# A change to a kernel

A Trainium2 kernel in raw Bass. Each change is traced through the code before it is run; then its result is given, and at the end why.

## The inputs

From the reference program:

~~~python
D_MODEL = 2048
BATCH = 1
SEQ = 512
DEPTH = 2
SSM_WIDTH = D_MODEL // 2
SSM_GROUP = 16
SSM_GROUPS = SSM_WIDTH // SSM_GROUP
SSM_STATE = 64
ATTN_WIDTH = D_MODEL - SSM_WIDTH
HEAD_DIM = 64
ATTN_HEADS = ATTN_WIDTH // (2 * HEAD_DIM)
MIX_WIDTH = SSM_WIDTH + ATTN_WIDTH
IN_WIDTH = 2 * SSM_WIDTH + 4 * ATTN_WIDTH
ROPE_THETA = 10000.0
Q_BLOCK = 128
NORM_EPS = 1e-6
DT_MIN = 1e-3
DT_MAX = 1e-1
DEPTH_2 = 1
GDN_HEADS = 8
GDN_DK = 128
GDN_DV = 128
GDN_CONV = 4
GDN_CHUNK = 64
GDN_QK = GDN_HEADS * GDN_DK
GDN_V = GDN_HEADS * GDN_DV
GDN_CONV_CH = 2 * GDN_QK + GDN_V
SWA_HEADS = 16
SWA_KV_HEADS = 4
SWA_HEAD_DIM = 64
SWA_WINDOW = 128
SWA_BLOCK = 128
SWA_Q = SWA_HEADS * SWA_HEAD_DIM
SWA_KV = SWA_KV_HEADS * SWA_HEAD_DIM
REL_BUCKETS = 32
REL_MAX_DIST = 128
EPS = 1e-6
IN_SPLITS = (GDN_QK, GDN_QK, GDN_V, GDN_V, GDN_HEADS, GDN_HEADS,
             SWA_Q, SWA_KV, SWA_KV, SWA_Q, D_MODEL, D_MODEL)
IN_COLS = sum(IN_SPLITS)
_first_inputs = second_inputs
def setup_inputs(seed=0):
    out = dict(first_inputs(seed))
    for name, value in second_inputs(seed + 1).items():
        if name != "x":
            out[name + "_2"] = value
    return out
def setup_inputs(seed=0):
    import zlib
    import numpy as np
    out = dict(_drawn_inputs(seed))
    spreads = {}
    factors = {'norm_g': 8.0,
     'ssm_a_re': 64.0,
     'ssm_a_im': 59.024,
     'ssm_b_re': 64.0,
     'ssm_b_im': 64.0,
     'ssm_c_re': 64.0,
     'ssm_c_im': 64.0,
     'ssm_log_step': 64.0,
     'b_glu': 8.0,
     'lam_q1': 5.209,
     'lam_k1': 8.0,
     'lam_q2': 8.0,
     'lam_k2': 2.944,
     'sub_g': 8.0,
     'a_log_2': 3.468,
     'gdn_norm_gain_2': 3.532}
    for name, (base, spread) in spreads.items():
        noise = np.random.default_rng([zlib.crc32(name.encode()), seed]).standard_normal(out[name].shape)
        drawn = base * np.exp(spread * noise) if base else spread * noise
        out[name] = __import__('jax').numpy.asarray(drawn.astype(out[name].dtype))
    for name, factor in factors.items():
        out[name] = (out[name] * factor).astype(out[name].dtype)
    return out
~~~

## The kernel

This version passes the check below. Parts that the changes do not touch are left out, as marked.

~~~python
import math
from contextlib import ExitStack
from dataclasses import dataclass
from typing import Any, Callable
import numpy as np
import concourse.bass as bass
from concourse import mybir
F32 = mybir.dt.float32
I32 = mybir.dt.int32
ALU = mybir.AluOpType
ACT = mybir.ActivationFunctionType
AX = mybir.AxisListType.X
P = 128
D = 2048
T = 512
KT = D // P
TT = T // P
HALF = 1024
HT = HALF // P
# ... lines 20 to 22 left out
SHIFT, SCALE, GATE = range(3)
# ... lines 24 to 30 left out
GH = 8
# ... lines 32 to 34 left out
M, AD, SU = ALU.mult, ALU.add, ALU.subtract
# ... lines 36 to 71 left out
    at, n = {}, 0
    for k, v in (*parts.items(), *later.items()):
        at[k] = (n, v.shape[1])
# ... lines 75 to 79 left out
    def wait_ge(self, sem, value):
        if value > self.reached.get(id(sem), 0):
            self.reached[id(sem)] = value
            if self.e is not None:
                self.e.wait_ge(sem, value)
    def mine(self):
        return self.newest
    def then_inc(self, sem, n):
        return self
    def matmul(self, *a, **k):
        return self.e.matmul(*a, **k) if self.e else self
    def transpose(self, *a):
        return self.e.transpose(*a) if self.e else self
    def activation(self, *a, **k):
        return self.e.activation(*a, **k) if self.e else self
    def tensor_tensor(self, *a):
        return self.e.tensor_tensor(*a) if self.e else self
    def tensor_scalar(self, *a):
        return self.e.tensor_scalar(*a) if self.e else self
    def scalar_tensor_tensor(self, o, a, s, b, op0, op1):
        return self.e.scalar_tensor_tensor(out=o, in0=a, scalar=s, in1=b, op0=op0, op1=op1) if self.e else self
    def tensor_copy(self, *a):
        return self.e.tensor_copy(*a) if self.e else self
    def memset(self, *a):
        return self.e.memset(*a) if self.e else self
# ... lines 105 to 114 left out
    def dma_start(self, dst, src):
        return self.e.dma_start(dst, src, allow_slow_non_contiguous=True) if self.e else self
class Signal:
    def __init__(self, sem, owner=None):
        self.sem, self.owner, self.n, self.total, self.value = sem, owner, 0, 0, {}
    def up(self, *event):
        self.n += 1
        self.value[event] = self.n
        self.owner.newest = (self.sem, self.n)
        return self.sem, 1
    def landing(self, *event):
        self.n += 16
        self.value[event] = self.n
        return self.sem, 16
    def of(self, *event):
        return self.sem, self.value.get(event, 0)
# ... lines 131 to 135 left out
        self.where, self.before, self.tenant, self.left = {}, {}, {}, {}
    def take(self, *tile):
        i = self.open.pop(0)
        self.where[tile], self.before[tile] = i, self.tenant.get(i)
        self.tenant[i] = tile
    def give(self, *tile):
        self.open.append(self.where[tile])
    def at(self, *tile):
        return self.places[self.where[tile]]
    def leave(self, tile, pair):
        self.left.setdefault(tile, {})[id(pair[0])] = pair
    def clear(self, *tile):
        return list(self.left.get(self.before[tile], {}).values())
@dataclass
class Dense:
# ... lines 151 to 154 left out
    tokens: bool
# ... lines 156 to 159 left out
    @property
    def kb(self):
# ... lines 162 to 168 stand in the diff
        acc += per
        while alive and acc >= 1:
            acc -= 1
            if next(filler, "done") == "done":
                alive = False
    for _ in filler:
        pass
def run_all(g):
    for _ in g:
        pass
def build(nc, d, out, at, ncols):
    ctx = ExitStack()
    with ctx:
        pe, dve, act, pool, sp = (Program() for _ in range(5))
# ... lines 183 to 187 left out
        def sb(name, shape, c, dt=F32):
            return c.enter_context(nc.sbuf_tensor(name, shape, dt))
# ... lines 190 to 197 left out
        convw, hp = sb("convw", [P, 4, 24], ctx), sb("headp", [P, 2, GH], ctx)
# ... lines 199 to 210 left out
        for l in range(2):
# ... lines 212 to 233 left out
            m["wT"] = [sb(f"wT{l}{b}", [P, TT, T], att) for b in range(2)]
# ... lines 235 to 238 left out
        two = ExitStack()
        const_two = sb("const_two", [P, ncols - split], two)
# ... lines 241 to 247 stand in the diff
        band, k2, q2 = sb("band", [P, 16, 256], two), sb("k2", [P, 2, T], two), sb("q2", [P, 2, T], two)
        two.close()
        mixed_mem = ExitStack()
        mixed = sb("mixed", [P, KT, T], mixed_mem)
        mixed_mem.close()
        bank_ap = [ctx.enter_context(nc.psum_tensor(f"bank{i}", [P, 512], F32)) for i in range(8)]
        banks = aux = Room(bank_ap)
        aslots = Room(spare)
        wslots, mslots = Room([wring[:, i, :, :] for i in range(4)]), Room([mring[:, i, :, :] for i in range(3)])
        temps = Room([tring[:, i, :] for i in range(NTEMP)])
# ... lines 258 to 264 left out
        x_stored, out_stored = sem("x_stored"), sem("out_stored")
# ... lines 266 to 272 left out
        turned = sem("turned", pe)
# ... lines 274 to 279 left out
        d_step = sem("dve_step", dve)
# ... lines 281 to 285 left out
        taken_d = sem("taken_by_dve", dve)
# ... lines 287 to 289 left out
        delta_d = sem("delta_by_dve", dve)
        resid = sem("residual_ready", dve)
# ... lines 292 to 296 left out
        taken_a = sem("taken_by_act", act)
        ssm_a = sem("ssm_by_act", act)
        att_a = sem("attention_by_act", act)
        delta_a = sem("delta_by_act", act)
# ... lines 301 to 310 left out
        ident, eps = K("ident"), col(2)
# ... lines 312 to 315 left out
        plan = []
        def do(*step):
            plan.append(step)
        behind, carried, following = [], [0.0, 0.0], []
        def carry():
            carried[1] += carried[0]
            while behind and carried[1] >= 1:
                carried[1] -= 1
                if next(behind[0], "done") == "done":
                    behind.pop(0)
        def finish_behind(left):
            while len(behind) > left:
                if next(behind[0], "done") == "done":
                    behind.pop(0)
        def follow(more):
            for gen in list(following):
                if next(gen, "done") == "done":
                    following.remove(gen)
            if more is not None:
                next(more)
                following.append(more)
        def settle():
            while following:
                follow(None)
                yield
# ... lines 341 to 343 left out
        def dense(job, after=None):
            jid = len(jobs)
            jobs.append(job)
            for b in blocks_of(jid):
                wslots.take(*b)
                do("load", *b)
            for j in range(job.tiles):
                banks.take(jid, j)
                for q in range(job.kt // 4):
                    do("mm", jid, j, q)
                    if q < job.kt // 4 - 1:
                        follow(None)
                        carry()
                        yield
                do(job.use, jid, j, *job.args)
                banks.give(jid, j)
                follow(after(j) if after else None)
                carry()
                yield
            for b in blocks_of(jid):
                wslots.give(*b)
# ... lines 365 to 377 left out
        def step_group(ids, q, after=None):
# ... lines 379 to 398 left out
        def modulation(m):
# ... lines 400 to 413 left out
            blocks = list(range(first_ * P, last_ * P, 512))
# ... lines 415 to 551 left out
        def layer_dense(l, w, n0, use, *args, tokens=None, n=256):
            rhs, ready = h_tiles(l)
            if tokens == "steps":
                rhs = lambda k, s: hTs[l][:, k, s:T:STEPS]
            elif tokens:
                rhs = lambda k, j: hTs[l][:, k, j * P:(j + 1) * P]
            return Dense(w, KT, n0, n, tokens is not None, rhs, ready, use, (l, *args))
# ... lines 559 to 574 left out
        def dense_zs(l, h0):
            job = layer_dense(l, d["w_in"][l], HALF + h0 * P, "save_zs", h0)
# ... lines 577 to 663 left out
        def pair_products(l, h0):
            c0 = h0 * P
            for which in range(2):
                job = layer_dense(l, d["w_in"][l], (2 + which) * HALF + c0, "rotate", h0, which)
# ... lines 668 to 728 left out
        def glu(l):
            wg = d["w_glu"][l]
            def y_dense(n0, use):
                return Dense(wg, HT, n0, 256, False, lambda k: xTs[l][:, HT + k, :], lambda k: [ssm_d.of("yT", l, k)], use, (l, n0 % HALF // P))
            for n0 in range(0, HALF, 256):
# ... lines 734 to 736 left out
                yield from dense(y_dense(HALF + n0, "glu_gate"))
                yield from dense(y_dense(n0, "glu_out"))
# ... lines 739 to 744 stand in the diff
                    temps.take("old", l, n0 // P + j)
                    do("old_fetch", l, n0 // P + j)
# ... lines 747 to 753 stand in the diff
        def block_one(l):
            beside = beside_states(l)
# ... lines 756 to 796 left out
        OFF, o_ = {}, 0
# ... lines 798 to 801 left out
        w_two = d["w_in_2"][0]
        def make_band():
            for h in range(16):
                aux.take("band", h)
                temps.take("band", h)
                do("band", h)
                aux.give("band", h)
                temps.give("band", h)
                yield
# ... lines 811 to 825 stand in the diff
                    temps.take("conv", h0, which, j)
                yield from dense(conv_job(h0, which), lambda j: conv_unit(h0, which, j))
            yield from dense(layer_dense(2, w_two, OFF["za"] + h0 * P, "keep_za2", h0))
            yield from settle()
        def delta(h):
# ... lines 831 to 835 left out
            bank("d_beta")
            bank("d_kk")
            bank("d_kq")
            do("d_qd", h)
            yield
            bank("d_kturn")
# ... lines 842 to 847 stand in the diff
                aux.give("d_lo", h, n)
                yield
# ... lines 850 to 888 left out
        def kv_products():
            def after(j):
                def unit():
                    yield from root_of("k", j)
                    do("k_unit", j)
                    temps.give("ks", j)
                    temps.give("root", "k", j)
# ... lines 896 to 901 left out
        def swa_products(kv):
            def after(j):
                def unit():
                    yield from root_of("q", kv, j)
                    do("q_unit", kv, j)
                    temps.give("qs", kv, j)
                    temps.give("root", "q", kv, j)
# ... lines 909 to 914 left out
        def window(kv):
# ... lines 916 to 922 left out
            def values(hp_, n):
# ... lines 924 to 986 left out
        for which in range(2):
            for j in range(2):
                temps.take("conv", 0, which, j)
        do("raw_clear")
        for q in range(4):
            run_all(step_group(group, q, lambda jid, j: conv_unit(0, group.index(jid), j)))
# ... lines 993 to 999 stand in the diff
        do("gate_sums")
        aux.give("gate_sums")
        for h0 in range(2, GH, 2):
            interleave(delta_pair(h0 - 2), beside_delta(h0), 48 / 32)
        interleave(delta_pair(GH - 2), branch_gates(4), 1)
        do("fence", "delta")
        do("band_fetch")
        run_all(kv_products())
        run_all(swa_products(0))
        for kv in range(1, 4):
            interleave(window(kv - 1), beside_window(kv), 24 / 16)
# ... lines 1011 to 1024 stand in the diff
        def fence_of(program):
            def fence(*name):
                fences.setdefault(name, {})[id(program)] = program.mine()
            return fence
        def job_slot(jid, k):
            job = jobs[jid]
# ... lines 1031 to 1054 left out
        J = [slice(j * P, (j + 1) * P) for j in range(TT)]
        def tensor():
            def room(pairs):
                for p in pairs:
                    pe.wait_ge(*p)
            def mm(jid, j, q):
                job, bank = jobs[jid], banks.at(jid, j)
                if q == 0:
                    room(banks.clear(jid, j))
                for k in range(4 * q, 4 * q + 4):
                    k0 = k // job.kb * job.kb
                    pe.wait_ge(*w_in[wslots.where[jid, k0]].of(jid, k0))
                    room(job.ready(k))
                    blk = job_slot(jid, k)
# ... lines 1069 to 1075 stand in the diff
                    elif closes:
                        i.then_inc(*w_used.up(jid, k0))
                    if closes:
                        wslots.leave((jid, k0), pe.mine())
            def vec_turn():
# ... lines 1081 to 1087 left out
                pe.transpose(bank[:, 277:373], v[0:96, 384:512], ident[0:96, 0:96]).then_inc(*turned.up("vec"))
                temps.leave(("vrow",), pe.mine())
            def x_turn(j, k0):
# ... lines 1091 to 1096 left out
                i.then_inc(*turned.up("x", j, k0))
            def ada_turn(m, n0):
                acc, bank = temps.at("acc", m, n0), aux.at("mod", m)
# ... lines 1100 to 1117 left out
            def first_turn(j):
                bank, acc, row = aux.at("mod", 0), temps.at("acc", 0, j), temps.at("arow", j)
# ... lines 1120 to 1234 left out
            def w_turn(l, h, i):
# ... lines 1236 to 1240 left out
                t.then_inc(*turned.up("w", l, h, i))
                temps.leave(("e", l, h, i, 0), pe.mine())
            def values(l, h):
# ... lines 1244 to 1246 left out
                pe.wait_ge(*taken_d.of("v", l, h // 2 * 2, TT - 1))
                for kt in range(TT):
                    t = pe.matmul(bank[:, kt * P:T], lay[l]["v"][b][:, kt, hh * P:(hh + 1) * P], lay[l]["wT"][hh][:, kt, kt * P:T],
                                  start=kt == 0, stop=kt == TT - 1)
                t.then_inc(*valued.up(l, h))
            def band_(h):
                room(aux.clear("band", h))
                pe.wait_ge(*two_in.all())
# ... lines 1255 to 1260 stand in the diff
                pe.wait_ge(*delta_d.of("g"))
                pe.wait_ge(*const_two_in.all())
                for j in range(TT):
                    i = pe.matmul(bank[:, GH * j:GH * (j + 1)], K("tri"), gates[:, 0, j, :], start=True, stop=True)
# ... lines 1265 to 1269 left out
            def d_decay(h):
                bank = aux.at("d_decay", h)
                room(aux.clear("d_decay", h))
                pe.wait_ge(*delta_d.of("gates"))
# ... lines 1274 to 1276 left out
            def d_beta(h):
# ... lines 1278 to 1282 left out
            def d_kk(h):
                bank, (_, k, _) = aux.at("d_kk", h), qkv_of(h)
                room(aux.clear("d_kk", h))
                for w in range(2):
                    pe.wait_ge(*delta_d.of("unit", h // 2 * 2, w, 1))
                pe.wait_ge(*taken_a.of("conv_v", h // 2 * 2, 1))
# ... lines 1289 to 1316 left out
            def d_lo(h, n):
# ... lines 1318 to 1337 left out
            def d_w(h):
# ... lines 1339 to 1353 left out
            def d_step(h, c):
# ... lines 1355 to 1364 left out
                if c < NCH - 1:
                    bank = aux.at("d_s", h, c)
                    room(aux.clear("d_s", h, c))
                    pe.matmul(bank[:, 0:P], dq(h, KD)[rows, J[j]], dq(h, VN)[rows, J[j]], start=True, stop=True).then_inc(
# ... lines 1369 to 1380 left out
            def p_turn(hp_, n):
# ... lines 1382 to 1386 left out
                t.then_inc(*turned.up("p", hp_, n))
# ... lines 1388 to 1398 left out
                t.then_inc(*valued.up("w", hp_, n))
                temps.leave(("pT", hp_, n), pe.mine())
# ... lines 1401 to 1414 stand in the diff
                if kind in steps:
# ... lines 1416 to 1421 left out
        def vector():
            def room(pairs):
                for p in pairs:
                    dve.wait_ge(*p)
            def own():
                dve.wait_ge(*dve.mine())
            def tt(o, a, b, op):
                own()
                dve.tensor_tensor(o, a, b, op).then_inc(*d_step.up())
            def ts(o, a, s1, s2, op0, op1=None):
                own()
                (dve.tensor_scalar(o, a, s1, s2, op0, op1) if op1 else dve.tensor_scalar(o, a, s1, None, op0)).then_inc(*d_step.up())
            def stt(o, a, s, b, op0, op1):
                own()
                dve.scalar_tensor_tensor(o, a, s, b, op0, op1).then_inc(*d_step.up())
# ... lines 1437 to 1464 left out
                dve.tensor_copy(convw[:, :, :], bank[:, 277:373].rearrange("p (i c) -> p i c", i=4)).then_inc(*vec_ready.up("conv"))
# ... lines 1466 to 1485 left out
            def ada_sum(m, n0, k):
                acc, wv, c = temps.at("acc", m, n0), mslots.at("ada", m, n0, k)[:, 0, :], cact[:, int(m == 3), k:k + 1]
# ... lines 1488 to 1496 left out
            def first_sum(j, k0):
                acc, place = temps.at("acc", 0, j), aslots.at("first", SCALE, j, k0)
# ... lines 1499 to 1551 left out
            def sum_square(name, l, n):
                acc = temps.at("sum" + name, l)
# ... lines 1554 to 1791 left out
            def values(l, h):
                dve.wait_ge(*valued.of(l, h))
                room(temps.clear("raw", l, h))
                dve.tensor_copy(temps.at("raw", l, h), aux.at("val", l, h)[:, :]).then_inc(*att_d.up("raw", l, h))
# ... lines 1796 to 1809 left out
            def glu_gate(jid, j, l, n):
                s, z = temps.at("glu", l, n + j), temps.at("z", l, n + j)
                dve.wait_ge(*temp_in[temps.where["z", l, n + j]].of("z", l, n + j))
                dve.wait_ge(*taken_a.of("glu", l, n + j))
                dve.tensor_tensor(s, s, z, M).then_inc(*taken_d.up("glu", l, n + j))
                temps.leave(("z", l, n + j), dve.mine())
            def glu_out(jid, j, l, n):
# ... lines 1817 to 1819 left out
                dve.wait_ge(*taken_d.of("glu", l, n))
                dve.wait_ge(*ssm_d.of("yT", l, NK - 1))
                dve.scalar_tensor_tensor(xTs[l][:, n, :], banks.at(jid, j)[:, :], vcol("b_glu", l, n), s, AD, M).then_inc(
# ... lines 1823 to 1825 left out
            def residual(jid, j, l, n):
# ... lines 1827 to 1831 left out
                dve.scalar_tensor_tensor(hTs[l][:, n, :], banks.at(jid, j)[:, :], mod[:, l, 32 + n:33 + n], old, M, AD).then_inc(
                    *resid.up(l, n))
                banks.leave((jid, j), dve.mine())
                temps.leave(("old", l, n), dve.mine())
            def band_(h):
                dve.wait_ge(*scored.of("band", h))
                room(temps.clear("band", h))
                dve.wait_ge(*const_two_in.all())
# ... lines 1840 to 1851 stand in the diff
                own()
                dve.tensor_tensor(x2, x2, x1, ALU.min).then_inc(*delta_d.up("soft"))
                dve.wait_ge(*delta_a.of("soft"))
                ts(x3, x2, 2.0, None, AD)
                own()
                dve.reciprocal(x3, x3).then_inc(*d_step.up())
# ... lines 1858 to 1865 left out
                dve.wait_ge(*delta_a.of("a_log"))
                own()
                dve.scalar_tensor_tensor(g_, g_, -1.0, hp[:, 0, :].unsqueeze(1).broadcast_to([P, TT, GH]), M, M).then_inc(
                    *delta_d.up("g"))
            def gate_sums():
# ... lines 1871 to 1873 left out
                dve.tensor_copy(cum, bank[:, 0:TT * GH].rearrange("p (j h) -> p j h", j=TT)).then_inc(*delta_d.up("cum"))
                dve.wait_ge(*delta_full.of("tot"))
                dve.tensor_copy(tot, bank[:, 64:64 + TT * GH].rearrange("p (j h) -> p j h", j=TT)).then_inc(*delta_d.up("tot"))
                aux.leave(("gate_sums",), dve.mine())
                own()
                dve.tensor_tensor(kde, tot, cum, SU).then_inc(*delta_d.up("kde"))
                dve.wait_ge(*delta_a.of("kde"))
# ... lines 1881 to 1896 stand in the diff
                        dve.wait_ge(*delta_full.of("vturn", h))
                        dve.wait_ge(*delta_g.of("qd", h))
                else:
                    room(passed("h2"))
            def unit(h0, which, j):
                dst, acc, r = qkv2[(h0 // 2) % 2][:, 2 * which + j, :], temps.at("conv", h0, which, j), temps.at("root", "unit", h0, which, j)
                qkv_left(h0)
                dve.wait_ge(*root_ready.of("unit", h0, which, j))
                dve.scalar_tensor_tensor(dst, acc, P ** -0.5 if which == 0 else 1.0, r, M, M).then_inc(*delta_d.up("unit", h0, which, j))
                temps.leave(("conv", h0, which, j), dve.mine())
                temps.leave(("root", "unit", h0, which, j), dve.mine())
# ... lines 1908 to 1919 left out
            def d_decay(h):
# ... lines 1921 to 1923 left out
                for j in range(TT):
                    dve.tensor_scalar(dec[:, J[j]], bank[:, J[j]], gates[:, 2, j, h:h + 1], 0.0, SU, ALU.min).then_inc(
                        *delta_d.up("dec_part", h, j))
                dve.wait_ge(*delta_a.of("dec", h))
                dve.tensor_tensor(four(dec), four(dec), tri4, M).then_inc(*delta_d.up("dec", h))
            def d_beta(h):
# ... lines 1930 to 1934 left out
            def d_kk(h):
                dve.wait_ge(*delta_full.of("kk", h))
                own()
                dve.tensor_tensor(dq(h, LT), dq(h, LT), aux.at("d_kk", h)[:, :], M).then_inc(*delta_d.up("LT", h))
# ... lines 1939 to 1969 left out
            def d_lo(h, n):
# ... lines 1971 to 2049 left out
            def w_soften(hp_, n):
# ... lines 2051 to 2062 left out
                dve.reciprocal(st[:, 8:10], st[:, 6:8]).then_inc(*d_step.up())
# ... lines 2064 to 2067 left out
            def p_values(hp_, n):
                bank = aux.at("p_val", hp_, n)
                dve.wait_ge(*valued.of("w", hp_, n))
                dve.wait_ge(*taken_a.of("zb", hp_))
# ... lines 2072 to 2075 left out
            def mix_first(jid, j, n):
# ... lines 2077 to 2081 left out
                dve.tensor_tensor(mixed[:, n, :], banks.at(jid, j)[:, :], g, M).then_inc(*taken_d.up("first", n))
                banks.leave((jid, j), dve.mine())
                temps.leave(("old_ga", n), dve.mine())
            def mix_second(jid, j, n):
# ... lines 2086 to 2089 left out
                dve.tensor_tensor(s, banks.at(jid, j)[:, :], s, M).then_inc(*d_step.up())
                banks.leave((jid, j), dve.mine())
                own()
# ... lines 2093 to 2101 stand in the diff
            steps = dict(vec_turn=vec_turn, x_turn=x_turn, first_sum=first_sum, first_out=first_out, sum_square=sum_square,
                         norm_roots=norm_roots, norm_scale=norm_scale, norm_final=norm_final, prm_turn=prm_turn, rope=rope, ada_sum=ada_sum, ada_out=ada_out, norm_square=norm_square, norm_root=norm_root,
                         keep_u=keep_u, c_turn=c_turn, ssm_params=ssm_params, c_power=c_power,
# ... lines 2105 to 2111 stand in the diff
                         mix_second=mix_second, o_turn=o_turn, fence=fence_of(dve))
            steps["lambda"] = lambda_
            dve.memset(ones[:, :], 1.0).then_inc(*d_ones.up())
            for kind, *a in plan:
                if kind in steps:
                    steps[kind](*a)
        def scalar():
            def room(pairs):
                for p in pairs:
                    act.wait_ge(*p)
            def own():
                act.wait_ge(*act.mine())
            def vec_fetch():
                v = temps.at("vrow")
                def rows(at_, n, name, c0=0, width=P):
                    act.dma_start(v[at_[0]:at_[0] + n, P * at_[1] + c0:P * at_[1] + c0 + width],
                                  bass.AP(d[name].tensor, 0, [[width, n], [1, width]])).then_inc(*vec_in.landing())
# ... lines 2129 to 2342 left out
            def w_turn(l, h, i):
# ... lines 2344 to 2347 left out
                act.wait_ge(*turned.of("w", l, h, i))
                act.activation(wT[:, 0:i + 1, i * P:(i + 1) * P], aux.at("w_turn", l, h, i)[:, 0:L].rearrange("p (k t) -> p k t", k=i + 1),
                               ACT.Copy).then_inc(*att_a.up("wT", l, h, i))
                aux.leave(("w_turn", l, h, i), act.mine())
            def glu_gate(jid, j, l, n):
# ... lines 2353 to 2355 left out
                act.activation(temps.at("glu", l, n), banks.at(jid, j)[:, :], ACT.Sigmoid, bias=vcol("b_glu", l, 8 + n)).then_inc(
                    *taken_a.up("glu", l, n))
                banks.leave((jid, j), act.mine())
            def two_constants():
                room(passed("h2"))
# ... lines 2361 to 2368 stand in the diff
                act.wait_ge(*delta_d.of("soft"))
                act.activation(gates[:, 8, :, :], gates[:, 8, :, :], ACT.Exp).then_inc(*delta_a.up("soft"))
            def gate_sums():
                act.wait_ge(*delta_d.of("kde"))
                act.activation(gates[:, 4, :, :], gates[:, 2, :, :], ACT.Exp).then_inc(*a_step.up())
# ... lines 2374 to 2385 stand in the diff
                    act.activation(acc, acc, ACT.Silu).then_inc(*taken_a.up("conv", h0, which, j))
                else:
# ... lines 2388 to 2390 left out
                    act.activation(qkv2[(h0 // 2) % 2][:, 4 + j, :], acc, ACT.Silu).then_inc(*taken_a.up("conv_v", h0, j))
                    temps.leave(("conv", h0, which, j), act.mine())
            def keep_za2(jid, j, l, h0):
                act.wait_ge(*x_stored.of(2))
                swish(regions[0][:, h0 + j, :], jid, j, "za2", h0 + j)
            def d_decay(h):
                bank, dec, eg = aux.at("d_decay", h), dq(h, DEC), dq(h, EG)
                act.wait_ge(*delta_d.of("dec_part", h, TT - 1))
                act.activation(eg, bank[:, :], ACT.Exp).then_inc(*delta_a.up("eg", h))
                aux.leave(("d_decay", h), act.mine())
                act.activation(dec, dec, ACT.Exp).then_inc(*delta_a.up("dec", h))
            def d_lo(h, n):
# ... lines 2403 to 2407 left out
                act.activation(dq(h, PM), aux.at("d_lo", h, n)[:, :], ACT.Copy).then_inc(*delta_a.up("P", h, n))
                aux.leave(("d_lo", h, n), act.mine())
            def d_w(h):
                act.wait_ge(*delta_full.of("w", h))
                act.activation(dq(h, PM), aux.at("d_w", h)[:, :], ACT.Copy).then_inc(*delta_a.up("w", h))
                aux.leave(("d_w", h), act.mine())
            def keep_qk(name, jid, j, *event):
# ... lines 2415 to 2417 left out
                act.activation(s, banks.at(jid, j)[:, :], ACT.Copy).then_inc(*taken_a.up(name, *event))
# ... lines 2419 to 2426 left out
            def save_gate(jid, j, l, name, n):
# ... lines 2428 to 2430 left out
                act.activation(s, banks.at(jid, j)[:, :], ACT.Sigmoid).then_inc(*taken_a.up(name, n + j))
                banks.leave((jid, j), act.mine())
                own()
                act.dma_start(g_saved[int(name == "gb"), n + j], s).then_inc(*stored(name, n + j).landing(name, n + j))
# ... lines 2435 to 2443 left out
            def p_turn(hp_, n):
                W2 = 2 * (P if n == 0 else 256)
                room(temps.clear("pT", hp_, n))
                act.wait_ge(*turned.of("p", hp_, n))
                act.activation(temps.at("pT", hp_, n)[:, 0:W2], aux.at("p_turn", hp_, n)[:, 0:W2], ACT.Copy).then_inc(
# ... lines 2449 to 2457 stand in the diff
            steps = dict(rope=rope, norm_square=norm_square, norm_root=norm_root, x_store=x_store, norm_shift=norm_shift, norm_roots=norm_roots,
                         vec_fetch=vec_fetch, vec_turn=vec_turn, x_turn=x_turn, first_keep=first_keep, sum_square=sum_square,
# ... lines 2460 to 2466 stand in the diff
            for kind, *a in plan:
                if kind in steps:
                    steps[kind](*a)
        def gpsimd():
            def room(pairs):
                for p in pairs:
                    pool.wait_ge(*p)
            def own():
                if pool.mine():
                    pool.wait_ge(*pool.mine())
# ... lines 2477 to 2560 left out
            def band_(h):
# ... lines 2562 to 2583 left out
        def sync():
            def room(pairs):
                for p in pairs:
                    sp.wait_ge(*p)
            def temp_load(key, src):
                i = temps.where[key]
                sp.dma_start(temps.at(*key), src).then_inc(*temp_in[i].landing(*key))
            def load(jid, k0):
                job = jobs[jid]
                room(wslots.clear(jid, k0))
                sp.dma_start(job_slot(jid, k0)[:, 0:job.kb, 0:job.n],
                             job.w[k0 * P:(k0 + job.kb) * P, job.n0:job.n0 + job.n].rearrange("(k p) n -> p k n", p=P)).then_inc(
                    *w_in[wslots.where[jid, k0]].landing(jid, k0))
                if job.use == "glu_gate":
                    l, n = job.args
                    if k0 == 0:
                        for j in range(2):
                            sp.wait_ge(*stored("zs", l, n + j).of("zs", l, n + j))
                            room(temps.clear("z", l, n + j))
                            temp_load(("z", l, n + j), z_saved[l, n + j])
            def first_fetch(part, j, k0):
                n0 = part * D + 4 * j * P
                room(aslots.clear("first", part, j, k0))
                sp.dma_start(aslots.at("first", part, j, k0), d["w_ada"][0][k0 * P:(k0 + 4) * P, n0:n0 + 512].rearrange(
                    "(k p) n -> p k n", p=P)).then_inc(*first_landed(part, j, k0).landing(part, j, k0))
            def old_fetch(l, n):
                room(temps.clear("old", l, n))
                sp.wait_ge(*x_stored.of(l))
                temp_load(("old", l, n), x_saved[n])
            def gate_fetch(name, n):
# ... lines 2614 to 2624 stand in the diff
                sp.dma_start(regions[1][:, 4 * j:4 * j + 4, :].rearrange("p k t -> p (k t)"),
                             d["x"][0][j * P:(j + 1) * P, :]).then_inc(*x_in[j].landing())
            for kind, *a in plan:
                if kind in steps:
                    steps[kind](*a)
            sp.wait_ge(*out_stored.all())
            sp.wait_ge(*x_stored.all())
            sp.wait_ge(*band_out.all())
            for s in temp_out:
                sp.wait_ge(*s.all())
# ... lines 2635 to 2672 left out
    table, at = constants()
# ... lines 2674 to 2683 left out
~~~

## The check

Each version is built for the chip and then run in the instruction-level simulator with its race detector on. The run must end, and the outputs must be finite and agree with the reference within bounds. A version can fail by a data race, a semaphore race, a deadlock, NaN or inf, wrong values, a read of memory that it has not written, or a refusal by the build. The simulator fills memory that was never written with NaN and refuses most reads of bytes that still belong to an earlier tile. The race detector takes semaphore waits and drains, with what follows from them, as order. Queue order serves between TensorE's matmuls and transposes, except in the row-tile case below; on another engine it does not order a compute instruction's write after an earlier compute instruction's read, whatever the distance. It also counts as data races, when nothing orders them, two engines on one PSUM bank and 32-partition quadrant, reads included; two matmuls from different row tiles of one tiling mode into one bank and quadrant; and two Pool instructions in which different Q7 cores both read or both write the same 16 partitions, the cores being counted from each operand's start partition. A wait on an engine's compute instruction covers its earlier compute instructions. Most reads of SBUF or PSUM bytes last written under another tensor's name are refused, padding included.

## Change 1, to the kernel above

~~~diff
--- before.py
+++ after.py
@@ -162,7 +162,7 @@
         return 4 if self.n > 256 else 8
     @property
     def tiles(self):
-        return TT if self.tokens else self.n // P
+        return TT if self.tokens else max(self.n // P, 1)
 def interleave(main, filler, per=1.0):
     acc, alive = 0.0, True
     for _ in main:
@@ -241,7 +241,7 @@
         gates = sb("gates", [P, 10, TT, GH], two)
         qkv2 = [sb(f"qkv2{i}", [P, 6, T], two) for i in range(2)]
         delta_mem = ExitStack()
-        raw = sb("raw", [P, T + 3], delta_mem)
+        raws = sb("raws", [P, 2, T + 3], delta_mem)
         dring = sb("dring", [P, 18, T], delta_mem)
         S_st = [[sb(f"S{n}{i}", [P, P], delta_mem) for i in range(2)] for n in range(2)]
         delta_mem.close()
@@ -739,6 +739,16 @@
                 for j in range(2):
                     temps.give("z", l, n0 // P + j)
                     temps.give("glu", l, n0 // P + j)
+        def leave(k0):
+            yield
+            for j in range(TT):
+                aux.take("o_turn", j, k0)
+                do("o_turn", j, k0)
+                aux.give("o_turn", j, k0)
+                if j % 2:
+                    yield
+            for j in range(TT):
+                do("o_store", j, k0)
         def add_gated(l, w, rhs, ready):
             for n0 in range(0, D, 256):
                 for j in range(2):
@@ -747,7 +757,7 @@
                 def after(j, n=n0 // P):
                     if l < 2:
                         sum_squares(l, n + j)
-                    return None
+                    return leave(n + j - 3) if l == 2 and (n + j) % 4 == 3 else None
                 yield from dense(Dense(w, KT, n0, 256, False, rhs, ready, "residual", (l, n0 // P)), after)
                 for j in range(2):
                     temps.give("old", l, n0 // P + j)
@@ -811,15 +821,14 @@
         def conv_job(h0, which):
             return layer_dense(2, w_two, OFF[("qa", "ka", "va")[which]] + h0 * P, "conv", h0, which)
         def conv_unit(h0, which, j):
-            def unit():
+            yield
+            do("conv_rest", h0, which, j)
+            yield
+            if which < 2:
                 yield from root_of("unit", h0, which, j)
                 do("unit", h0, which, j)
-                temps.give("conv", h0, which, j)
                 temps.give("root", "unit", h0, which, j)
-            if which < 2:
-                return unit()
             temps.give("conv", h0, which, j)
-            return None
         def gdn_products(h0, done=0):
             for which in range(done, 3):
                 for j in range(2):
@@ -842,6 +851,7 @@
             bank("d_vturn")
             yield
             bank("d_first")
+            yield
             for n in range(1, 6):
                 aux.take("d_lo", h, n)
                 do("d_lo", h, n)
@@ -993,7 +1003,12 @@
         for n in range(2):
             for i in range(2):
                 temps.take("delta", n, i)
-        run_all(dense(layer_dense(2, w_two, OFF["ba"], "keep_ba", tokens="blocks", n=2 * GH)))
+        temps.take("ba")
+        run_all(dense(layer_dense(2, w_two, OFF["ba"], "keep_ba", n=2 * GH)))
+        aux.take("ba_turn")
+        do("ba_turn")
+        aux.give("ba_turn")
+        temps.give("ba")
         do("gates")
         interleave(gdn_products(0, 2), make_band(), 1)
         aux.take("gate_sums")
@@ -1011,14 +1026,9 @@
         interleave(window(3), branch_gates(3), 24 / 16)
         do("fence", "window")
         mix()
+        do("fence", "mixed")
         run_all(add_gated(2, d["w_out_2"][0], lambda k: mixed[:, k, :], lambda k: [taken_d.of("mixed", k)]))
-        do("fence", "end")
-        for j in range(TT):
-            for k0 in range(0, KT, 4):
-                aux.take("o_turn", j, k0)
-                do("o_turn", j, k0)
-                aux.give("o_turn", j, k0)
-            do("o_store", j)
+        run_all(settle())
         fences = {}
         def passed(*name):
             return [p for p in fences.get(name, {}).values() if p]
@@ -1069,7 +1079,8 @@
                     if job.tokens:
                         i = pe.matmul(bank[:, 0:job.n], job.rhs(k, j), blk[:, k - k0, 0:job.n], start=k == 0, stop=k == job.kt - 1)
                     else:
-                        i = pe.matmul(bank[:, :], blk[:, k - k0, j * P:(j + 1) * P], job.rhs(k), start=k == 0, stop=k == job.kt - 1)
+                        m = min(P, job.n)
+                        i = pe.matmul(bank[0:m, :], blk[:, k - k0, j * P:j * P + m], job.rhs(k), start=k == 0, stop=k == job.kt - 1)
                     closes = j == job.tiles - 1 and k == k0 + job.kb - 1
                     if k == job.kt - 1:
                         i.then_inc(*dense_full.up(jid, j))
@@ -1255,6 +1266,14 @@
                 pe.wait_ge(*const_two_in.all())
                 pe.matmul(aux.at("band", h)[:, 0:SW_W], relb[0:32, h:h + 1].broadcast_to([32, P]), K("hot")[0:32, :], start=True,
                           stop=True).then_inc(*scored.up("band", h))
+            def ba_turn():
+                bank, ba = aux.at("ba_turn"), temps.at("ba")
+                room(aux.clear("ba_turn"))
+                pe.wait_ge(*taken_a.of("ba_tile"))
+                for j in range(TT):
+                    i = pe.transpose(bank[:, 2 * GH * j:2 * GH * (j + 1)], ba[0:2 * GH, J[j]], ident[0:2 * GH, 0:2 * GH])
+                i.then_inc(*turned.up("ba"))
+                temps.leave(("ba",), pe.mine())
             def gate_sums():
                 bank = aux.at("gate_sums")
                 room(aux.clear("gate_sums"))
@@ -1401,14 +1420,14 @@
             def o_turn(j, k0):
                 bank = aux.at("o_turn", j, k0)
                 room(aux.clear("o_turn", j, k0))
-                pe.wait_ge(*resid.of(2, KT - 1))
+                pe.wait_ge(*resid.of(2, k0 + 3))
                 for k in range(4):
                     i = pe.transpose(bank[:, k * P:(k + 1) * P], regions[1][:, k0 + k, j * P:(j + 1) * P], ident)
                 i.then_inc(*turned.up("o", j, k0))
             steps = dict(mm=mm, vec_turn=vec_turn, x_turn=x_turn, ada_turn=ada_turn, first_row=first_row, first_turn=first_turn,
                          norm_square=norm_square, norm_sum=norm_sum, prm_turn=prm_turn, root_sum=root_sum, u_turn=u_turn,
                          c_turn=c_turn, e_turn=e_turn, drive=drive, lags=lags, add_up=add_up, y_turn=y_turn, scores=scores,
-                         w_turn=w_turn, values=values, band=band_, gate_sums=gate_sums, d_decay=d_decay, d_beta=d_beta, d_kk=d_kk,
+                         w_turn=w_turn, values=values, band=band_, ba_turn=ba_turn, gate_sums=gate_sums, d_decay=d_decay, d_beta=d_beta, d_kk=d_kk,
                          d_kq=d_kq, d_kturn=d_kturn, d_vturn=d_vturn, d_first=d_first, d_lo=d_lo, d_join=d_join, d_w=d_w, d_v=d_v,
                          d_step=d_step, w_scores=w_scores, p_turn=p_turn, p_values=p_values, o_turn=o_turn, fence=fence_of(pe))
             for kind, *a in plan:
@@ -1840,12 +1859,13 @@
                 dve.tensor_tensor(temps.at("band", h)[:, 0:SW_W], aux.at("band", h)[:, 0:SW_W], K("outside"), AD).then_inc(
                     *att_d.up("band", h))
                 aux.leave(("band", h), dve.mine())
-            def keep_ba(jid, j, l):
-                bank = banks.at(jid, j)
+            def ba_turn():
+                bank = aux.at("ba_turn")[:, 0:2 * GH * TT].rearrange("p (j h) -> p j h", j=TT)
                 dve.wait_ge(*two_in.all())
-                dve.wait_ge(*taken_a.of("ba", j))
-                dve.tensor_tensor(gates[:, 7, j, :], bank[:, GH:2 * GH], hp[:, 1, :], AD).then_inc(*taken_d.up("ba", j))
-                banks.leave((jid, j), dve.mine())
+                dve.wait_ge(*taken_a.of("ba"))
+                dve.tensor_tensor(gates[:, 7, :, :], bank[:, :, GH:2 * GH], hp[:, 1, :].unsqueeze(1).broadcast_to([P, TT, GH]), AD).then_inc(
+                    *taken_d.up("ba"))
+                aux.leave(("ba_turn",), dve.mine())
             def gates_():
                 g_, x1, x2, x3 = (gates[:, i, :, :] for i in (0, 7, 8, 9))
                 ts(x2, x1, -1.0, None, M)
@@ -1881,16 +1901,18 @@
                 dve.scalar_tensor_tensor(nbeg, eG, -1.0, beta, M, M).then_inc(*delta_d.up("gates"))
             def raw_clear():
                 room(passed("h2"))
-                dve.memset(raw[:, 0:3], 0.0).then_inc(*delta_d.up("raw"))
+                dve.memset(raws[:, :, 0:3], 0.0).then_inc(*delta_d.up("raw"))
             def conv(jid, j, l, h0, which):
-                c, acc = HT * which + h0 + j, temps.at("conv", h0, which, j)
+                c, acc, raw = HT * which + h0 + j, temps.at("conv", h0, which, j), raws[:, j, :]
                 dve.wait_ge(*delta_a.of("raw", h0, which, j))
                 room(temps.clear("conv", h0, which, j))
                 dve.tensor_scalar(acc, raw[:, 0:T], convw[:, 0, c:c + 1], None, M).then_inc(*d_step.up())
-                for i in range(1, 4):
-                    own()
-                    dve.scalar_tensor_tensor(acc, raw[:, i:i + T], convw[:, i, c:c + 1], acc, M, AD).then_inc(
-                        *(taken_d.up("conv", h0, which, j) if i == 3 else d_step.up()))
+                stt(acc, raw[:, 1:1 + T], convw[:, 1, c:c + 1], acc, M, AD)
+            def conv_rest(h0, which, j):
+                c, acc, raw = HT * which + h0 + j, temps.at("conv", h0, which, j), raws[:, j, :]
+                stt(acc, raw[:, 2:2 + T], convw[:, 2, c:c + 1], acc, M, AD)
+                own()
+                dve.scalar_tensor_tensor(acc, raw[:, 3:3 + T], convw[:, 3, c:c + 1], acc, M, AD).then_inc(*taken_d.up("conv", h0, which, j))
             def qkv_left(h0):
                 if h0 >= 4:
                     for h in (h0 - 4, h0 - 3):
@@ -2093,9 +2115,9 @@
                 dve.tensor_tensor(mixed[:, n, :], mixed[:, n, :], s, AD).then_inc(*taken_d.up("mixed", n))
                 temps.leave(("old_gb", n), dve.mine())
             def o_turn(j, k0):
-                if k0 % 8 == 0:
+                if j % 2 == 0:
                     row = regions[0][:, 4 * j:4 * j + 4, :].rearrange("p k t -> p (k t)")
-                    room(passed("end"))
+                    room(passed("mixed"))
                     dve.wait_ge(*turned.of("o", j, k0))
                     dve.tensor_copy(row[:, k0 * P:(k0 + 4) * P], aux.at("o_turn", j, k0)[:, :]).then_inc(*taken_d.up("o", j, k0))
                     aux.leave(("o_turn", j, k0), dve.mine())
@@ -2105,7 +2127,7 @@
                          angle_turn=angle_turn, rotate_in=rotate_in, scan=scan, rotate_out=rotate_out, lags=lags,
                          y_turn=y_turn, rotate=rotate, keep_v=keep_v, soften=soften, weigh=weigh, values=values,
                          root_invert=root_invert, head_out=head_out, glu_gate=glu_gate, glu_out=glu_out, residual=residual,
-                         band=band_, keep_ba=keep_ba, gates=gates_, gate_sums=gate_sums, raw_clear=raw_clear, conv=conv, unit=unit, d_decay=d_decay,
+                         band=band_, ba_turn=ba_turn, gates=gates_, gate_sums=gate_sums, raw_clear=raw_clear, conv=conv, conv_rest=conv_rest, unit=unit, d_decay=d_decay,
                          d_beta=d_beta, d_kk=d_kk, d_kq=d_kq, d_kturn=d_kturn, d_vturn=d_vturn, d_first=d_first, d_lo=d_lo,
                          d_join=d_join, d_v=d_v, d_step=d_step_, d_keep=d_keep, d_out=d_out, k_unit=k_unit, keep_v2=keep_v2,
                          q_unit=q_unit, w_scores=w_scores, w_soften=w_soften, p_values=p_values, mix_first=mix_first,
@@ -2361,8 +2383,15 @@
                 act.dma_start(const_two[:, :], d["const"][:, split:]).then_inc(*const_two_in.landing())
             def keep_ba(jid, j, l):
                 room(passed("h2"))
+                room(temps.clear("ba"))
                 act.wait_ge(*dense_full.of(jid, j))
-                act.activation(gates[:, 1, j, :], banks.at(jid, j)[:, 0:GH], ACT.Sigmoid).then_inc(*taken_a.up("ba", j))
+                act.activation(temps.at("ba")[0:2 * GH, :], banks.at(jid, j)[0:2 * GH, :], ACT.Copy).then_inc(*taken_a.up("ba_tile"))
+                banks.leave((jid, j), act.mine())
+            def ba_turn():
+                bank = aux.at("ba_turn")[:, 0:2 * GH * TT].rearrange("p (j h) -> p j h", j=TT)
+                act.wait_ge(*turned.of("ba"))
+                act.activation(gates[:, 1, :, :], bank[:, :, 0:GH], ACT.Sigmoid).then_inc(*taken_a.up("ba"))
+                aux.leave(("ba_turn",), act.mine())
             def gates_():
                 act.wait_ge(*two_in.all())
                 act.activation(hp[:, 0, :], hp[:, 0, :], ACT.Exp).then_inc(*delta_a.up("a_log"))
@@ -2374,12 +2403,13 @@
                 act.activation(gates[:, 6, :, :], gates[:, 6, :, :], ACT.Exp).then_inc(*delta_a.up("kde"))
             def conv(jid, j, l, h0, which):
                 act.wait_ge(*delta_d.of("raw"))
-                prev = (h0, which, j - 1) if j else (h0, which - 1, 1) if which else (h0 - 2, 2, 1)
+                prev = (h0, which - 1, j) if which else (h0 - 2, 2, j)
                 if prev[0] >= 0:
                     act.wait_ge(*taken_d.of("conv", *prev))
                 act.wait_ge(*dense_full.of(jid, j))
-                act.activation(raw[:, 3:T + 3], banks.at(jid, j)[:, :], ACT.Copy).then_inc(*delta_a.up("raw", h0, which, j))
+                act.activation(raws[:, j, 3:T + 3], banks.at(jid, j)[:, :], ACT.Copy).then_inc(*delta_a.up("raw", h0, which, j))
                 banks.leave((jid, j), act.mine())
+            def conv_rest(h0, which, j):
                 acc = temps.at("conv", h0, which, j)
                 act.wait_ge(*taken_d.of("conv", h0, which, j))
                 if which < 2:
@@ -2449,9 +2479,9 @@
                     *att_a.up("pT", hp_, n))
                 aux.leave(("p_turn", hp_, n), act.mine())
             def o_turn(j, k0):
-                if k0 % 8:
+                if j % 2:
                     row = regions[0][:, 4 * j:4 * j + 4, :].rearrange("p k t -> p (k t)")
-                    room(passed("end"))
+                    room(passed("mixed"))
                     act.wait_ge(*turned.of("o", j, k0))
                     act.activation(row[:, k0 * P:(k0 + 4) * P], aux.at("o_turn", j, k0)[:, :], ACT.Copy).then_inc(*taken_a.up("o", j, k0))
                     aux.leave(("o_turn", j, k0), act.mine())
@@ -2460,7 +2490,7 @@
                          root_square=root_square, root_sum=root_sum, u_turn=u_turn, keep_za=keep_za, save_zs=save_zs,
                          ssm_fetch=ssm_fetch, ssm_params=ssm_params, sine=sine, e_place=e_place, e_turn=e_turn, drive=drive,
                          bc_place=bc_place, gelu=gelu, soften=soften, w_turn=w_turn, glu_gate=glu_gate,
-                         two_constants=two_constants, keep_ba=keep_ba, gates=gates_, gate_sums=gate_sums, conv=conv, keep_za2=keep_za2, d_decay=d_decay, d_lo=d_lo, d_w=d_w,
+                         two_constants=two_constants, keep_ba=keep_ba, ba_turn=ba_turn, gates=gates_, gate_sums=gate_sums, conv=conv, conv_rest=conv_rest, keep_za2=keep_za2, d_decay=d_decay, d_lo=d_lo, d_w=d_w,
                          keep_k2=keep_k2, keep_q2=keep_q2, keep_zb=keep_zb, save_gate=save_gate, w_soften=w_soften, p_turn=p_turn,
                          o_turn=o_turn, fence=fence_of(act))
             steps["lambda"] = lambda_
@@ -2614,11 +2644,10 @@
                 room(temps.clear("old_" + name, n))
                 sp.wait_ge(*stored(name, n).of(name, n))
                 temp_load(("old_" + name, n), g_saved[int(name == "gb"), n])
-            def o_store(j):
+            def o_store(j, k0):
                 row = regions[0][:, 4 * j:4 * j + 4, :].rearrange("p k t -> p (k t)")
-                for k0 in range(0, KT, 4):
-                    sp.wait_ge(*(taken_a if k0 % 8 else taken_d).of("o", j, k0))
-                sp.dma_start(out[0, j * P:(j + 1) * P, :], row).then_inc(*out_stored.landing(j))
+                sp.wait_ge(*(taken_a if j % 2 else taken_d).of("o", j, k0))
+                sp.dma_start(out[0, j * P:(j + 1) * P, k0 * P:(k0 + 4) * P], row[:, k0 * P:(k0 + 4) * P]).then_inc(*out_stored.landing(j, k0))
             steps = dict(load=load, first_fetch=first_fetch, old_fetch=old_fetch, gate_fetch=gate_fetch, o_store=o_store)
             sp.dma_start(const[:, :], d["const"][:, 0:split]).then_inc(*const_in.landing())
             for j in range(TT):
~~~

### Trace

1. Hunks in order.
 - `tiles` becomes `max(self.n // P, 1)`.
 - `raw` [P, 515] becomes `raws` [P, 2, 515].
 - New generator `leave(k0)` uses aux banks, `o_turn` and `o_store`. `add_gated` returns it for l == 2 when (n+j) % 4 == 3.
 - `conv_unit` becomes a generator that emits `conv_rest`. `delta` gains one yield after `d_first`.
 - The ba job loses `tokens="blocks"` and gains temp "ba", bank "ba_turn" and the step `ba_turn`.
 - Fence "end" becomes "mixed" and moves before `add_gated`; the final `o_turn` loop becomes `settle()`.
 - `mm` writes `bank[0:m, :]`. PE gains `ba_turn`, and its `o_turn` waits for `resid.of(2, k0 + 3)`.
 - DVE: `ba_turn`, `raw_clear`, `conv`/`conv_rest`, and `o_turn` by j parity. ACT: the matching steps.
 - SP: `o_store(j, k0)`, on semaphore `out_stored`.

2. The ba job has n = 16. `layer_dense` with tokens None gives rhs from `h_tiles`, and `Dense.tokens` is False. `tiles` = max(0, 1) = 1 and `kb` = 8. For k = 0, 7 and 15, m = 16, stationary `blk[:, k-k0, 0:16]`, output `bank[0:16, :]`, 512 fp32 columns. That is one bank, and the start partition is 0. `closes` is true at k = 7 and k = 15; k = 15 takes the `dense_full` increment and then `wslots.leave`. For the other jobs n is at least P, so m = P and the slice is what it was.

3. Can anything read rows 16 to 127 of that bank? ACT `keep_ba` reads `[0:2 * GH, :]` only, after `dense_full.of(jid, j)`. It writes `temps.at("ba")[0:16, :]` after `room(temps.clear("ba"))`, then leaves the bank with its own newest event. DVE no longer touches this bank, so the missing DVE `banks.leave` loses nothing.

4. PE `ba_turn`: `pe.wait_ge(*taken_a.of("ba_tile"))`, then four transposes of `ba[0:16, J[j]]` into columns 16j to 16j+15, ending at column 63. The input has 16 partitions and the identity is 16 by 16. Only written rows are read. `turned.up("ba")` sits on the last one, and the Trainium skill's TensorE page says matmuls complete in program order, so it covers all four. `temps.leave(("ba",), pe.mine())` follows that increment, so the next tenant of the slot waits for the reads.

5. Do ACT and DVE meet in that bank? ACT waits `turned.of("ba")`, reads columns 0:8 of each group and raises `taken_a` "ba". DVE waits `taken_a.of("ba")` before its read. Both call `aux.leave(("ba_turn",), ...)`, so a later tenant waits for both. The DVE operands are one PSUM input [P, 4, 8], and `hp[:, 1, :]` broadcast from SBUF. `gates_` then reads `gates[:, 7]` through `ts`, whose `own()` waits for the write. `gates[:, 1]` precedes DVE's wait. The ACT write of `gates` comes after `room(passed("h2"))` in `keep_ba` on the same engine. Closed.

6. `conv` and `raws`, in `dense`. Tile 0 emits conv(h0,0,0), and the follow runs the new generator to its first yield. Tile 1's q = 0 follow emits conv_rest(h0,0,0). conv(h0,0,1) comes after q = 3. The next job's q = 0 follow emits conv_rest(h0,0,1), and conv(h0,1,0) comes after that. So each `conv_rest` stands before the next user of its buffer half.

7. Is the overwrite of `raws[:, j, 3:]` ordered? ACT waits `taken_d.of("conv", *prev)` with prev = (h0, which-1, j), or (h0-2, 2, j) for which = 0. That event is on the fourth tap in `conv_rest`, the last reader, and DVE's earlier taps are covered by it. For h0 = 0, which = 0, prev[0] = -2 and no wait is needed. The v tap for h0-2 was planned before `settle()` ended the previous `gdn_products`.

8. `step_group` body is left out. If it follows once per finished tile as its `after` suggests, the order is conv00, conv01, rest00, conv10, rest01, conv11. rest(0,0,0) precedes conv10 and rest(0,0,1) precedes conv11. The printed lines give no reverse order, and waits point to earlier plan positions.

9. DVE chain: tap 0 writes acc, and `stt` calls `own()` before tap 1. `conv_rest` calls `own()` twice more, so each read of acc follows a wait on the newest DVE event. The columns 0:3 of both halves are set by `memset(raws[:, :, 0:3])`, and ACT's first write follows `delta_d.of("raw")`. ACT `conv_rest` waits `taken_d.of("conv", ...)` before Silu; it comes before `root_of` and `unit` in the generator. For which = 2 the `temps.leave` precedes the generator's give.

10. Temp slots: conv temps live about two follows longer. Between one tile's start of a unit and the end of the next tile there are four follows. NTEMP and `root_of` are left out, so the pool's peak cannot be formed. A shortage would stop the build at `self.open.pop(0)`. "ba" takes one slot beside four "delta" slots, when the delta pairs have not begun.

11. Space: `raws` adds 2060 bytes in `delta_mem`. That phase's tensors come to 4120 + 36864 + 2048 = 43032 bytes. The later tensors start after `delta_mem.close()`, so their addresses stay. The total cannot be formed from the printed lines.

12. `leave`: at n+j = 3, 7, 11 and 15, k0 = 0, 4, 8 and 12. residual(2, k0+3) is already in the plan. PE waits `resid.of(2, k0 + 3)`, and DVE's earlier residuals are covered by it. It reads `regions[1][:, k0..k0+3]`; later residuals write other n. The last one at k0 = 12 is driven out by `run_all(settle())`.

13. Banks for `o_turn`: each is taken and given at once; PE waits `aux.clear`. j = 0, 2 go to DVE, j = 1, 3 to ACT, and each calls `aux.leave`. SP picks `taken_a if j % 2 else taken_d`, matching the writers.

14. Is `regions[0]` free while `add_gated` still runs? Its matmuls read `mixed`, and its residual reads temps, `mod` and the bank. The rows of `regions[0]` are written after `room(passed("mixed"))`, whose pairs include PE's newest event after the final `mix` matmul. Earlier users (za2 and the like) are consumed by then. `mix` itself is left out; the printed `mix_first` and `mix_second` write `mixed` and temps. The row for j occupies columns 4j to 4j+3, and each store reads only its 512-element part, just written.

15. Can SP's new early stores block a load that they need? `o_store` waits for `o_turn`, which waits for residuals of tiles whose loads and `old_fetch` stand earlier in the plan. Later loads merely wait behind it. Sixteen DMAs share `out_stored`, and the printed wait on it is `out_stored.all()`, the total, so a partial count deceives nobody.

16. The extra yield after `d_first` only shifts the interleaving; the aux take of `d_lo` still follows in order.

17. Weighing: no race, lost wait or unwritten read follows from the printed lines. The riskiest new access is the row write into `regions[0]` during `add_gated`, closed by `room(passed("mixed"))`; next is the reuse of `raws`, closed by the wait on `taken_d.of("conv", *prev)`. The residual doubt is a shortage of temps or space in unseen lines. The forecast is that the version passes.

Verdict before the run: it passes the check (chance of passing: 83 in 100).

### Result

The version passed the check. It also gave the right result on a Trainium2 chip.

## Why change 1 passed

A near version failed with a data race:

~~~text
PsumBankConflict: PSUM bank conflict (core 0): DVE READ(bank1) and the earlier Activation READ(bank1) both use PSUM bank 1, partitions 0-31, and nothing orders them: the earlier instruction is Activation instruction #708 and engine DVE is only synchronized with Activation instructions through #707.
Prior Instruction I-17780 : ACT Activation wait:S[turned]>=98 out=[dt.float32@gates_set+32:[[320, 128], [1, 32]]] in=[dt.float32@bank1_set:[[512, 128], [16, 4], [1, 8]], 0, 1, 0] func=ActivationFunctionType.Sigmoid  update:S[taken_by_act]++1
[cut]
~~~

From that version to this one:

~~~diff
--- before.py
+++ after.py
@@ -166,17 +166,12 @@
 def interleave(main, filler, per=1.0):
     acc, alive = 0.0, True
-    nm = nf = 0; mm_ = 0
     for _ in main:
         acc += per
         while alive and acc >= 1:
             acc -= 1
-            nf += 1
             if next(filler, "done") == "done":
-                alive = False; print("   filler ended at main", nm)
-        nm += 1
-    left = 0
+                alive = False
     for _ in filler:
-        left += 1
-    print("IL main", nm, "fill", nf, "left", left)
+        pass
 def run_all(g):
     for _ in g:
@@ -330,11 +325,7 @@
                     behind.pop(0)
         def finish_behind(left):
-            print("FINISH", left, "list", len(behind), "plan", len(plan))
-            cnt = 0
             while len(behind) > left:
-                cnt += 1
                 if next(behind[0], "done") == "done":
                     behind.pop(0)
-            print("  dumped", cnt)
         def follow(more):
             for gen in list(following):
@@ -1872,5 +1863,5 @@
                 bank = aux.at("ba_turn")[:, 0:2 * GH * TT].rearrange("p (j h) -> p j h", j=TT)
                 dve.wait_ge(*two_in.all())
-                dve.wait_ge(*turned.of("ba"))
+                dve.wait_ge(*taken_a.of("ba"))
                 dve.tensor_tensor(gates[:, 7, :, :], bank[:, :, GH:2 * GH], hp[:, 1, :].unsqueeze(1).broadcast_to([P, TT, GH]), AD).then_inc(
                     *taken_d.up("ba"))
~~~

The easiest place to break was the new `ba_turn` bank, which two engines read. PE transposes into it. ACT then waits for `turned.of("ba")`, reads the first 8 columns of each group through Sigmoid and raises `taken_a` "ba". DVE reads columns 8 to 15 of each group.

The line that keeps this right is DVE's `dve.wait_ge(*taken_a.of("ba"))`. It starts DVE's read only after ACT's read has completed, and PE's transposes are covered through ACT.

The near version had `dve.wait_ge(*turned.of("ba"))` there. Both engines then waited only for PE, and nothing ordered their two reads. Its message fits those lines. The earlier access is an ACT Sigmoid with input `[16, 4], [1, 8]` on bank1 and output at `gates_set+32`, which is `gates[:, 1]`. DVE's read is known only to follow ACT through #707, one short of #708. The printed part of the message does not name the DVE reader, but apart from debug prints and counters the wait in DVE's `ba_turn` is the only line that differs, and the version with the new wait passes.

The deciding rule is that two engines on one PSUM bank and quadrant conflict even when both only read. It comes from the message, and the Trainium skill's PSUM page agrees: ScalarE and VectorE reads of one bank and quadrant raise a collision, at disjoint columns too. The near version on a chip: not run.

The trace in hindsight. Step 5 decided it. It asked whether ACT and DVE meet in that bank and closed it with "DVE waits `taken_a.of("ba")` before its read". It did not say that two reads alone conflict, and step 17 ranked `regions[0]` and `raws` as riskier. Step 8 guessed at `step_group`; steps 10 and 11 lacked NTEMP and the space total; step 14 rested on the unseen `mix`. The pass settles that temps and space suffice in this build and that the simulator found no race in `raws` or in the early stores. The chip's right result is a separate run.

To carry over. When a change turns a PSUM tile into one that ACT and DVE both read, check that one reader waits for the other's completion, and not only for PE's write, even if they read different columns.
